# A change to a kernel

A Trainium2 kernel in Tile. Each change is traced through the code before it is run; then its result is given, and at the end why.

## The inputs

From the reference program:

~~~python
D_MODEL = 1024
BATCH = 1
SEQ = 256
DEPTH = 1
HEAD_DIM = 64
DIL_GROUPS = ((128, 1), (512, 4), (2048, 16))
A_HEADS_PER_GROUP = 4
A_HEADS = A_HEADS_PER_GROUP * len(DIL_GROUPS)
A_OUT = A_HEADS_PER_GROUP * HEAD_DIM
B_HEADS = 4
B_V_DIM = 2 * HEAD_DIM
B_OUT = B_HEADS * B_V_DIM
C_HEADS = 4
C_OUT = C_HEADS * HEAD_DIM
IDX_HEADS = 8
IDX_DIM = 64
TOPK_MAX = 256
D_FF = 2816
NUM_BUCKETS = 32
MAX_DISTANCE = 2048
BIAS_HEADS = A_HEADS + B_HEADS + C_HEADS
Q_BLOCK = 128
RMS_EPS = 1e-6
A_QKV_COLS = 3 * A_HEADS * HEAD_DIM
B_QK_COLS = 4 * B_HEADS * HEAD_DIM
B_V_COLS = B_HEADS * B_V_DIM
C_COLS = C_HEADS * HEAD_DIM + 2 * HEAD_DIM
IDX_COLS = IDX_HEADS * IDX_DIM + IDX_DIM + IDX_HEADS
GATE_COLS = 3 * D_MODEL
N_IN = A_QKV_COLS + B_QK_COLS + B_V_COLS + C_COLS + IDX_COLS + GATE_COLS
DEPTH_2 = 2
MEM_LEN = 256
MLA_HEADS = 8
MLA_NOPE = 64
MLA_ROPE = 32
MLA_V = 64
MLA_Q_RANK = 384
MLA_KV_RANK = 256
ROPE_BASE = 10000.0
NSA_HEADS = 8
NSA_KV_HEADS = 2
NSA_DH = 64
def setup_inputs(seed=0):
    out = dict(first_inputs(seed))
    for name, value in second_inputs(seed + 1).items():
        if name != "x":
            out[name + "_2"] = value
    return out
def setup_inputs(seed=0):
    import zlib
    import numpy as np
    out = dict(_drawn_inputs(seed))
    spreads = {}
    factors = {'diff_lambda': 6.145,
     'ffn2_norm': 3.001,
     'ln_in_g_2': 2.715,
     'ln_mem_g_2': 8.0,
     'ln_mem_b_2': 5.563,
     'mla_cq_g_2': 8.0,
     'mla_ckv_g_2': 8.0,
     'nsa_pe_k_2': 8.0,
     'nsa_w1_k_2': 3.304,
     'nsa_b1_k_2': 8.0,
     'nsa_w2_k_2': 3.446,
     'nsa_pe_v_2': 8.0,
     'nsa_b1_v_2': 8.0,
     'ffn_conv_b_2': 6.474}
    for name, (base, spread) in spreads.items():
        noise = np.random.default_rng([zlib.crc32(name.encode()), seed]).standard_normal(out[name].shape)
        drawn = base * np.exp(spread * noise) if base else spread * noise
        out[name] = __import__('jax').numpy.asarray(drawn.astype(out[name].dtype))
    for name, factor in factors.items():
        out[name] = (out[name] * factor).astype(out[name].dtype)
    return out
~~~

## The kernel

This version passes the check below. Parts that the changes do not touch are left out, as marked.

~~~python
import math
from contextlib import ExitStack
import numpy as np
import concourse.bacc as bacc
import concourse.bass as bass
import concourse.tile as tile
from concourse import bass_utils, mybir
F32 = mybir.dt.float32
F32R = mybir.dt.float32r
BF16 = mybir.dt.bfloat16
AF = mybir.ActivationFunctionType
ALU = mybir.AluOpType
AX = mybir.AxisListType.X
S = 256
D = 1024
DFF = 2816
NEG = -float(2.0 ** 100)
SENT = -3.0e38
ALPHA = 4.0 ** 0.25
DIL = ((128, 1), (512, 4), (2048, 16))
P = 128
NRAW, NSPLIT, NPT, CV = 2, 4, 4, 512
def cols(*rs):
    return np.concatenate([np.arange(a, b) for a, b in rs])
def weight_plan():
# ... lines 26 to 48 left out
    for l in range(2):
        L = str(l)
# ... lines 51 to 60 left out
        plan["up" + L] = ("ffn_w_up_2", l, [cols((j * P, j * P + P), (DFF + j * P, DFF + j * P + P)) for j in range(2, 22)], 8)
        plan["dn" + L] = ("ffn_w_down_2", l, [r(D)], 2)
    return plan
def pack_weight(inp, entry):
    src, layer, groups, kc = entry
    if isinstance(src, tuple):
        if src[0] == "|":
            w = np.concatenate([inp[s][layer] for s in src[1:]], axis=0)
        else:
            w = np.concatenate([inp[s][layer] for s in src], axis=1)
    else:
        w = inp[src][layer]
    nk = w.shape[0] // P
# ... lines 74 to 84 left out
VEC = ["ffn1_norm", "mix_norm", "ffn2_norm", "ln_in_g_2", "ln_in_b_2", "ln_mem_g_2", "ln_mem_b_2"]
VEC_L = ["ln1_g_2", "ln1_b_2", "ln2_g_2", "ln2_b_2", "ln3_g_2", "ln3_b_2"]
def rel_bucket(dist):
    n = np.maximum(dist, 0)
    nf = np.maximum(n, 1).astype(np.float32)
    large = 16 + (np.log(nf / np.float32(16)) / np.float32(math.log(128)) * np.float32(16)).astype(np.int32)
    return np.where(n < 16, n, np.minimum(large, 31))
def shape_constants():
# ... lines 93 to 99 left out
    for g, (w, d) in enumerate(DIL + ((S, 1),)):
        ok = (dist >= 0) & (dist <= w) & (dist % d == 0)
        onehot[rel_bucket(dist)[ok], g, u[ok]] = 1.0
        neg[4 * g:4 * g + 4 if g < 3 else 20, ~ok] = NEG
    c["onehot"] = onehot
    c["uneg"] = neg
# ... lines 106 to 167 left out
class Kern:
    def __init__(self, tc, ctx, a, where):
        self.tc, self.nc, self.a, self.where = tc, tc.nc, a, where
        nc = self.nc
        pool = lambda n, b=1, **k: ctx.enter_context(tc.tile_pool(name=n, bufs=b, **k))
# ... lines 173 to 178 left out
        self.X = [self.act.tile([P, D], F32, name=f"X{t}") for t in range(2)]
        self.xT = [self.act.tile([P, 8, S], F32R, name="xT" + x) for x in "hl"]
# ... lines 181 to 184 left out
        self.mhalf = self.cst.tile([P, 16], F32, name="mhalf")
# ... lines 186 to 188 left out
    def const(self, name, shape, dt, pool=None):
        t = (pool or self.cst).tile(shape, dt, name="c_" + name)
        self.nc.sync.dma_start(t, self.a["c_" + name])
        return t
    def acc(self, shape=(P, 512)):
        return self.ps.tile(list(shape), F32, name="acc", tag="acc", bufs=4)
    def mm(self, shape=(P, 512)):
        return self.ps.tile(list(shape), F32, name="mm", tag="mm", bufs=2)
    def tp(self, shape=(P, 512)):
        return self.ps.tile(list(shape), F32, name="tp", tag="tp", bufs=2)
    def small(self, n, name="sm"):
        return self.sm.tile([P, n], F32, name=name, tag=f"sm{n}")
    def later(self, f):
        if f is not None:
            self.deferred.append(f)
    def flush(self):
        fs, self.deferred = self.deferred, []
        for f in fs:
            f()
    def fill(self, n=1):
        for _ in range(n):
            if self.jobs:
                self.jobs.pop(0)()
    def weave(self, gens, fills=(), skew=0):
        gens, fills = list(gens), list(fills)
        total, done, used = 3 * len(gens), 0, 0
        live = []
        def stage(g):
            nonlocal done, used
            ok = next(g, None) is not None
            done += 1
            while used < len(fills) and used * total < done * len(fills):
                fills[used]()
                used += 1
            return ok
        for i in range(len(gens) + skew):
            if i < len(gens):
                stage(gens[i])
            if i >= skew:
                while stage(gens[i - skew]):
                    pass
        while used < len(fills):
            fills[used]()
            used += 1
    def piece(self, name, i, pool=None):
        nc = self.nc
        off, n, width = self.where[name][i]
        src = self.a["w_" + name]
        raw = self.wp.tile([P, 2048], F32, name="wraw", tag="wraw", bufs=NRAW)
        hi, lo = [(pool or self.wp).tile([P, 2048], F32R, name="w" + x, tag="w" + x, bufs=2 if pool else NSPLIT)
                  for x in ("hi", "lo")]
        nc.sync.dma_start(raw[:, :n], bass.AP(tensor=src.tensor, offset=src.offset + off, ap=[[n, P], [1, n]]))
        for j in range(0, n, CV):
            e = min(n, j + CV)
            self.split(hi[:, j:e], lo[:, j:e], raw[:, j:e])
        v = lambda z: z[:, :n].rearrange("p (c n) -> p c n", n=width)
        return v(hi), v(lo)
    def product(self, out, pairs, first=True, last=True):
        n = len(pairs)
        for i, (x, y) in enumerate(((0, 0), (0, 1), (1, 0))):
            for j, (L, R) in enumerate(pairs):
                self.nc.tensor.matmul(out, L[x], R[y], start=first and i == j == 0, stop=last and i == 2 and j == n - 1)
    def split(self, hi, lo, src):
        self.nc.scalar.activation(hi, src, AF.Copy)
        self.nc.vector.tensor_tensor(lo, src, hi, op=ALU.subtract)
    def gain(self, i):
        g = self.act.tile([P, D], F32, name="gain", tag="gain", bufs=2)
        v = self.a["vec"]
        self.nc.sync.dma_start(g, bass.AP(tensor=v.tensor, offset=v.offset + i * D, ap=[[0, P], [1, D]]))
        return g
    def power(self, src, scale, eps):
        n = src.shape[-1]
        v = self.small(n, "pv")
        self.nc.vector.tensor_scalar(v, src, scale, eps, op0=ALU.mult, op1=ALU.add)
        r = self.small(n, "pr")
        self.nc.gpsimd.tensor_tensor(r, v, self.mhalf[:, :n], op=ALU.pow)
        return r
    def rms_x(self, t, g):
        nc = self.nc
        xn = self.tmp.tile([P, D], F32, name="xn", tag="xn")
        ss = self.small(1, "ss")
        nc.scalar.activation(xn, self.X[t], AF.Square, accum_out=ss)
        r = self.power(ss, 1.0 / D, 1e-6)
        for j in range(2):
            sl = slice(j * 512, j * 512 + 512)
            nc.vector.scalar_tensor_tensor(xn[:, sl], self.X[t][:, sl], r, g[:, sl], op0=ALU.mult, op1=ALU.mult)
        return xn
    def layer_norm(self, x, g, b):
        nc = self.nc
        st = self.sm.tile([P, 2, 6], F32, name="st", tag="st")
        for j in range(2):
            nc.vector.bn_stats(st[:, j], x[:, j * 512:j * 512 + 512])
        mv = self.small(2, "mv")
        nc.vector.bn_aggr(mv, st)
        r = self.power(mv[:, 1:2], 1.0, 1e-5)
        for j in range(2):
            sl = slice(j * 512, j * 512 + 512)
            nc.vector.scalar_tensor_tensor(x[:, sl], x[:, sl], mv[:, 0:1], g[:, sl], op0=ALU.subtract, op1=ALU.mult)
            nc.vector.scalar_tensor_tensor(x[:, sl], x[:, sl], r, b[:, sl], op0=ALU.mult, op1=ALU.add)
        return x
    def transpose(self, src, n):
        p = self.tp((P, n, P))
        for c in range(n):
            self.nc.tensor.transpose(p[:, c], src[:, c * P:(c + 1) * P], self.ident)
        return p
    def to_xT(self, t, src, dst=None):
        hi, lo = self.half(dst or self.xT, t)
        for j in range(2):
            p = self.transpose(src[:, j * 512:j * 512 + 512], 4)
            self.split(hi[:, j * 4:j * 4 + 4], lo[:, j * 4:j * 4 + 4], p)
    def half(self, xT, t):
        return [z[:, :, t * P:t * P + P] for z in xT]
    def hand_over(self, srcs, fills=1, both=False):
        self.to_xT(0, srcs[0])
        self.fill(fills)
        if both:
            self.to_xT(1, srcs[1])
        else:
            self.later(lambda: self.to_xT(1, srcs[1]))
    def units(self, name, xT, evac, groups=None, kp=2, outer="g"):
        info = self.where[name]
        ws = {}
        def unit(g, t):
            for gg in ([g] if outer == "g" else range(len(info) // kp)):
                if gg not in ws:
                    ws[gg] = [self.piece(name, gg * kp + k) for k in range(kp)]
            w = ws[g]
            width = info[g * kp][2]
            kc = info[g * kp][1] // width
            ps = self.mm()
            for k in range(kp):
                self.product(ps[:, :width], [([z[:, k * kc + c, t * P:t * P + P] for z in xT], [z[:, c] for z in w[k]])
                                             for c in range(kc)], k == 0, k == kp - 1)
            self.flush()
            self.later(evac(g, t, ps[:, :width]))
        gs = range(len(info) // kp) if groups is None else groups
        order = [(g, t) for g in gs for t in range(2)] if outer == "g" else [(g, t) for t in range(2) for g in gs]
        return [lambda g=g, t=t: unit(g, t) for g, t in order]
    def unitsT(self, name, xT, evac, groups=None):
        def unit(g):
            w = self.piece(name, g)
            ps = self.mm((P, 2, S))
            for f in range(2):
                self.product(ps[:, f], [([z[:, k, f * P:f * P + P] for z in w], [z[:, k] for z in xT]) for k in range(8)])
            self.flush()
            self.later(evac(g, ps))
        return [lambda g=g: unit(g) for g in (range(len(self.where[name])) if groups is None else groups)]
    def run(self, us):
        for u in us:
            u()
    def down_units(self, name, hT, accs, wk):
        pieces = {}
        def run(t, i):
            if i not in pieces:
                pieces[i] = self.piece(name, i, wk)
            w = pieces[i]
            for n in range(2):
                self.product(accs[t][n], [(hT(t, i, c), [z[:, c, n * 512:n * 512 + 512] for z in w]) for c in range(2)],
                             i == 0, i == 10)
        return run
    def swiglu(self, f, wk, norm, extra={}):
        nc = self.nc
        accs = [[self.acc() for n in range(2)] for t in range(2)]
        H, W = {}, {}
        def up(t, i):
            if i not in W:
                W[i] = [self.piece(f + "_gu", i * 2 + k) for k in range(2)]
            w = W[i]
            ps = self.mm()
            for k in range(2):
                self.product(ps, [([z[:, 4 * k + c, t * P:t * P + P] for z in self.xT], [z[:, c] for z in w[k]])
                                  for c in range(4)], k == 0, k == 1)
            self.flush()
            th = wk.tile([P, 256], F32, name="th", tag="th")
            nc.scalar.activation(th, ps[:, :256], AF.Tanh, scale=0.5)
            h1 = wk.tile([P, 256], F32, name="h1", tag="h1")
            nc.vector.scalar_tensor_tensor(h1, th, 1.0, ps[:, :256], op0=ALU.add, op1=ALU.mult)
            h2 = wk.tile([P, 256], F32, name="h2", tag="h2")
            nc.vector.tensor_tensor(h2, h1, ps[:, 256:], op=ALU.mult)
            def turn():
                p = self.transpose(h2, 2)
                hh, hl = H[t, i] = [wk.tile([P, 2, P], F32R, name="h" + x, tag=f"h{x}{t}", bufs=3) for x in "hl"]
                self.split(hh, hl, p)
            self.later(turn)
        dn = self.down_units(f + "_dn", lambda t, i, c: [z[:, c] for z in H[t, i]], accs, wk)
        def resid(t):
            for n in range(2):
                sl = slice(n * 512, n * 512 + 512)
                nc.vector.scalar_tensor_tensor(self.X[t][:, sl], accs[t][n], 0.25, self.X[t][:, sl],
                                               op0=ALU.mult, op1=ALU.add)
            return norm(t)
        for i in range(11):
            up(0, i)
            up(1, i)
            if i in extra:
                extra[i]()
            if i:
                dn(0, i - 1)
                if i < 10:
                    dn(1, i - 1)
        self.flush()
        dn(0, 10)
        r0 = resid(0)
        dn(1, 9)
        dn(1, 10)
        return r0, resid(1)
    def softmax_rows(self, ps, n, p, sums):
        nc = self.nc
        nm = self.small(4, "nm")
        nc.vector.tensor_reduce(nm[:, :n], ps, axis=AX, op=ALU.max, negate=True)
        for h in range(n):
            nc.scalar.activation(p[:, h], ps[:, h], AF.Exp, bias=nm[:, h:h + 1], accum_out=sums[:, h:h + 1])
    def p_transposed(self, p, n, wk, on_act=False):
        nc = self.nc
        pt = wk.tile([P, 4, P], F32, name="pt", tag="pt", bufs=NPT)
        t = self.transpose(p, n)
        if on_act:
            nc.scalar.activation(pt[:, :n], t, AF.Copy)
        else:
            nc.vector.tensor_copy(pt[:, :n], t)
        return pt
    def qk_norm(self, ps, nh, wk):
        nc = self.nc
        q = wk.tile([P, 512], F32, name="qn", tag="w2k", bufs=4)
        w = q[:, :nh * 64].rearrange("p (h e) -> p h e", e=64)
        nc.scalar.activation(q[:, :nh * 64], ps, AF.Square)
        ss = self.small(8, "ss8")
        nc.vector.tensor_reduce(ss[:, :nh], w, axis=AX, op=ALU.add)
        r = self.power(ss[:, :nh], 1.0 / 64, 1e-6)
        nc.vector.tensor_tensor(w, ps.rearrange("p (h e) -> p h e", e=64), r[:, :, None].to_broadcast([P, nh, 64]),
                                op=ALU.mult)
        return q
    def bias_tables(self, wk):
        nc = self.nc
        rb = wk.tile([32, 20], F32, name="rb")
        nc.sync.dma_start(rb, self.a["rel_bias"])
        big = wk.tile([P, 8, 384], F32, name="big", tag="late")
        oh = big[:32, :4]
        nc.sync.dma_start(oh, self.a["c_onehot"])
        self.udram = self.tc.dram_tile([20, 384], F32, name="udram")
        for i, (lo, hi) in enumerate(((0, 4), (4, 8), (8, 12), (12, 20))):
            p = self.tp()
            nc.tensor.matmul(p[:hi - lo, :384], rb[:, lo:hi], oh[:, i], start=True, stop=True)
            u, n = big[:8, 4 + i % 2], big[:8, 6 + i % 2]
            nc.sync.dma_start(n[:hi - lo], self.a["c_uneg"][lo:hi])
            nc.vector.tensor_tensor(u[:hi - lo], p[:hi - lo, :384], n[:hi - lo], op=ALU.add)
            nc.sync.dma_start(self.udram[lo:hi], u[:hi - lo])
    def bias_load(self, wk, sets):
        nc = self.nc
        u = self.udram
        hi = wk.tile([P, 6, S], F32R, name="bhi", tag="bhi")
        lo = wk.tile([P, 6, S], F32R, name="blo", tag="blo")
        at = 0
        for first, step, n in sets:
            raw = self.tmp.tile([P, 4, S], F32, name="hraw", tag="xn")
            nc.sync.dma_start(raw[:, :n], bass.AP(tensor=u.tensor, offset=u.offset + first * 384,
                                                  ap=[[1, P], [step * 384, n], [1, S]]))
            self.split(hi[:, at:at + n], lo[:, at:at + n], raw[:, :n])
            at += n
        return hi, lo
    def bias_mm(self, ps, b):
        nc = self.nc
        nc.tensor.matmul(ps, self.flip, b[0], start=True, stop=False)
        nc.tensor.matmul(ps, self.flip, b[1], start=False, stop=False)
    def mixer_setup(self, wk):
        nc, a = self.nc, self.a
        flip = self.const("flip", [P, P], F32, wk)
        self.flip = wk.tile([P, P], F32R, name="flipr")
        nc.vector.tensor_copy(self.flip, flip)
        self.causal = self.const("causal", [P, S], F32, wk)
        qkg = self.qkg = wk.tile([P, 7], F32, name="qkg")
        nc.sync.dma_start(qkg, a["qkg"])
        nc.vector.tensor_scalar(qkg[:, 0:6:2], qkg[:, 0:6:2], 0.125, None, op0=ALU.mult)
        nc.vector.tensor_scalar(qkg[:, 6:7], qkg[:, 6:7], 0.8, None, op0=ALU.mult)
        dl = wk.tile([P, 512], F32, name="dl", tag="w2k", bufs=4)
        d = a["dlam"]
        nc.sync.dma_start(dl[:, :S], bass.AP(tensor=d.tensor, offset=d.offset, ap=[[0, P], [1, S]]))
        dp = dl[:, 256:384].rearrange("p (i e) -> p i e", i=2)
        dv = dl[:, :256].rearrange("p (i j e) -> p i j e", i=2, j=2)
        nc.vector.tensor_tensor(dp, dv[:, :, 0], dv[:, :, 1], op=ALU.mult)
        de = wk.tile([P, 2], F32, name="de")
        nc.vector.tensor_reduce(de, dp, axis=AX, op=ALU.add)
        nc.scalar.activation(de, de, AF.Exp)
        nlam = self.nlam = wk.tile([P, 1], F32, name="nlam")
        nc.vector.tensor_tensor(nlam, de[:, 1:2], de[:, 0:1], op=ALU.subtract)
        nc.vector.tensor_scalar(nlam, nlam, -(0.8 - 0.6 * math.exp(0.0)), None, op0=ALU.add)
        self.bias_tables(wk)
    def mixer(self, wk, norm):
        nc, a = self.nc, self.a
        xT, qkg = self.xT, None
        cb = wk.tile([P, 8, S], F32, name="cb", tag="cb")
        widx = wk.tile([P, 2, 8], F32, name="widx")
        va = wk.tile([P, 2, 768], F32, name="va")
        vb = wk.tile([P, 2, 512], F32, name="vb")
        vc = wk.tile([P, 2, 64], F32, name="vc")
        oa = wk.tile([P, 2, 256], F32, name="oa")
        oc = wk.tile([P, 2, 256], F32, name="oc")
        th = wk.tile([P, 2, 2 * D], F32, name="th")
        selb = [wk.tile([P, S], BF16, name=f"selb{t}") for t in range(2)]
        def scaled(dst, src, c):
            nc.scalar.activation(dst, src, AF.Identity, scale=self.qkg[:, c:c + 1])
        def ev_idx(g_, t, ps):
            q = wk.tile([P, 512], F32, name="qi", tag="w2k", bufs=4)
            nc.scalar.activation(q, ps, AF.Copy)
            def turn():
                p = self.transpose(q, 4)
                nc.vector.tensor_copy(cb[:, 0:4, t * P:t * P + P], p)
            return turn
        def ev_c(g_, t, ps):
            q = self.qk_norm(ps[:, :320], 5, wk)
            dup = wk.tile([P, 4, 64], F32, name="dup", tag="dup")
            nc.vector.tensor_copy(dup[:, 0:2], q[:, None, 256:320].to_broadcast([P, 2, 64]))
            nc.vector.tensor_copy(dup[:, 2:4], ps[:, None, 320:384].to_broadcast([P, 2, 64]))
            nc.vector.tensor_copy(vc[:, t], ps[:, 384:448])
            nc.vector.tensor_copy(widx[:, t], ps[:, 448:456])
            def turn():
                p = self.tp((P, 4, P))
                for c in range(2):
                    nc.tensor.transpose(p[:, c], q[:, c * P:c * P + P], self.ident)
                    nc.tensor.transpose(p[:, 2 + c], dup[:, 2 * c:2 * c + 2], self.ident)
                sl = slice(t * P, t * P + P)
                scaled(cb[:, 5:7, sl], p[:, 0:2], 4)
                scaled(cb[:, 7, sl], p[:, 2], 5)
                nc.vector.tensor_copy(cb[:, 4, sl], p[:, 3])
            return turn
        def ev_aqk(g_, t, ps):
            q = self.qk_norm(ps, 8, wk)
            def turn():
                p = self.transpose(q, 4)
                sl = slice(t * P, t * P + P)
                nq = min(max(6 - 4 * g_, 0), 4)
                if nq:
                    scaled(qka[:, g_ * 4:g_ * 4 + nq, sl], p[:, :nq], 0)
                if nq < 4:
                    nc.vector.tensor_scalar(qka[:, g_ * 4 + nq:g_ * 4 + 4, sl], p[:, nq:], self.qkg[:, 1:2], None,
                                            op0=ALU.mult)
            return turn
        def ev_v(g_, t, ps):
            dst = (va[:, t, :512], va[:, t, 512:], vb[:, t])[g_]
            nc.scalar.activation(dst, ps, AF.Copy)
        def nk(t):
            return (256, 0) if t else (128, 128)
        def index(t):
            n, c0 = nk(t)
            nh = 512 // n
            w = wk.tile([P, S], F32, name="sc", tag="sc", bufs=2)[:, :n]
            for k0 in range(0, 4, nh):
# ... lines 536 to 541 left out
                for i in range(2):
                    r = wk.tile([P, 512], F32, name="rl", tag="w2k", bufs=4).rearrange("p (c k) -> p c k", k=n)
                    nc.scalar.activation(r, pss[i], AF.Relu, scale=0.125 * 8 ** -0.5)
                    for c in range(nh):
                        k = 2 * (k0 + c) + i
                        nc.vector.scalar_tensor_tensor(w, r[:, c], widx[:, t, k:k + 1],
                                                       self.causal[:, c0:] if k == 0 else w, op0=ALU.mult, op1=ALU.add)
                yield 1
            for i in range(8):
# ... lines 551 to 554 left out
        def attend_c(t, bias):
# ... lines 556 to 566 left out
            for i in range(2):
                p = wk.tile([P, 512], F32, name="pc", tag="w2k", bufs=4)
# ... lines 569 to 584 left out
        def attend_a(s0, t, bias):
            n, c0 = nk(t)
            banks = [(0, 2), (2, 3)] if t else [(0, 3)]
            pss = [[], []]
            for g0, g1 in banks:
# ... lines 590 to 599 left out
            for i in range(2):
                pr = self.tmp.tile([P, D], F32, name="pa", tag="xn")
# ... lines 602 to 633 left out
        qka = wk.tile([P, 12, S], F32, name="qka", tag="late")
        idx[1]()
        self.run(self.units("in_c", xT, ev_c))
        fills = self.units("in_aqk", xT, ev_aqk) + self.units("in_v", xT, ev_v)
        self.run(fills[:2])
        self.weave([index(0), index(1)], fills[2:5])
        bias = [b[:, :4] for b in self.bias_load(wk, [(16, 1, 4)])]
        self.weave([attend_c(0, bias), attend_c(1, bias)], fills[5:])
        bt = wk.tile([P, 8, S], F32, name="bt", tag="cb")
        def ev_bqk(g_, t, ps):
            q = self.qk_norm(ps, 8, wk)
            def turn():
                p = self.transpose(q, 4)
                scaled(bt[:, g_ * 4:g_ * 4 + 4, t * P:t * P + P], p, 2 + g_)
            return turn
        late = {}
        def ev_gate(g_, t, ps):
            i, n = divmod(g_, 2)
            dst = late["y"][:, t, n * 512:n * 512 + 512] if i == 2 else th[:, t, i * D + n * 512:i * D + n * 512 + 512]
            nc.scalar.activation(dst, ps, AF.Tanh, scale=0.5)
        fills = self.units("in_bqk", xT, ev_bqk) + self.units("in_gate", xT, ev_gate)
# ... lines 655 to 659 left out
        l = wk.tile([P, 3 * D], F32, name="late", tag="late")
        ob = l[:, :D].rearrange("p (t c) -> p t c", t=2)
        y = late["y"] = l[:, D:].rearrange("p (t c) -> p t c", t=2)
        def attend_b(h0, t, bias):
# ... lines 664 to 675 left out
            for i in range(2):
                p = wk.tile([P, 512], F32, name="pb", tag="w2k", bufs=4)
# ... lines 678 to 696 left out
        def turn_ac(t):
            hi, lo = self.half(xT, t)
            p = self.tp((P, 4, P))
            for c in range(2):
                nc.tensor.transpose(p[:, c], oa[:, t, c * P:c * P + P], self.ident)
                nc.tensor.transpose(p[:, 2 + c], oc[:, t, c * P:c * P + P], self.ident)
            self.split(hi[:, 0:4], lo[:, 0:4], p)
        def branch_ac(n, t):
            if n not in wac:
                wac[n] = self.piece("br_ac", n)
            yy = y[:, t, n * 512:n * 512 + 512]
            for i in (1, 0):
# ... lines 709 to 711 left out
                if i == 1:
                    nc.vector.scalar_tensor_tensor(yy, yy, 1.0, ps, op0=ALU.add, op1=ALU.mult)
                else:
                    ta = th[:, t, n * 512:n * 512 + 512]
                    nc.vector.scalar_tensor_tensor(ta, ta, 1.0, ps, op0=ALU.add, op1=ALU.mult)
                    nc.gpsimd.tensor_tensor(yy, yy, ta, op=ALU.add)
        def turn_b(t):
            hi, lo = self.half(xT, t)
            sq = wk.tile([P, 512], F32, name="sq", tag="w2k", bufs=4)
# ... lines 721 to 726 left out
            def turn():
                p = self.transpose(ob[:, t], 4)
                g = self.qkg[:, 6:7]
                nc.scalar.activation(hi[:, 4:8], p, AF.Identity, scale=g)
                nc.vector.scalar_tensor_tensor(lo[:, 4:8], p, g, hi[:, 4:8], op0=ALU.mult, op1=ALU.subtract)
# ... lines 732 to 735 left out
        def branch_b(n, t):
            if n not in wb:
                wb[n] = self.piece("br_b", n)
            yy = y[:, t, n * 512:n * 512 + 512]
            ps = self.mm()
            self.product(ps, [([z[:, 4 + c, t * P:t * P + P] for z in xT], [z[:, c] for z in wb[n]]) for c in range(4)])
            self.flush()
            b = th[:, t, D + n * 512:D + n * 512 + 512]
            nc.vector.scalar_tensor_tensor(b, b, 1.0, ps, op0=ALU.add, op1=ALU.mult)
            nc.vector.tensor_tensor(yy, yy, b, op=ALU.add)
# ... lines 746 to 756 left out
        def ev(n, t, ps):
            xs = self.X[t][:, n * 512:n * 512 + 512]
            nc.vector.scalar_tensor_tensor(xs, ps, 0.5, xs, op0=ALU.mult, op1=ALU.add)
            if n == 1:
                res.append(norm(t))
# ... lines 762 to 766 left out
        self.to_xT(1, y[:, 1])
        self.run(us[1:])
        return res
    def out_norm(self, name, add, norm):
        res = []
        def ev(n, t, ps):
            add(t, n, ps, self.X[t][:, n * 512:n * 512 + 512])
            if n == 1:
                res.append(norm(t))
        self.run(self.units(name, self.xT, ev))
        return res
    def layer_params(self, l, wk):
        nc = self.nc
        lp = wk.tile([P, 263], F32, name="lp")
        nc.sync.dma_start(lp, self.a["lpar"][l][:, :263])
        self.cqg, self.ckvg, self.b1 = lp[:, 0:3], lp[:, 3:5], lp[:, 5:7]
        self.pe = lp[:, 7:71].rearrange("p (s h i) -> p s h i", s=2, h=2)
        self.w2k, self.w2v = lp[:, 71:199], lp[:, 199:263]
    def memory_units(self, l, memT, wk):
        nc = self.nc
        kv = self.kv[l] = self.tc.dram_tile([P, 8, 512], F32, name=f"kv{l}")
        def keep(i, ps):
            s = wk.tile([P, 512], F32, name="kvs", tag="kvs", bufs=2)
            nc.scalar.activation(s, ps, AF.Copy)
            nc.sync.dma_start(kv[:, i], s)
        us = self.unitsT(f"xk{l}", memT, lambda g, ps: keep(g, ps.rearrange("p f s -> p (f s)")))
        return us + self.units(f"xv{l}", memT, lambda g, t, ps: keep(4 + 2 * t + g, ps))
    def nsa_mla(self, l, wk, fills):
        nc, a = self.nc, self.a
# ... lines 796 to 799 left out
        nqT = wk.tile([P, 4, S], F32, name="nqT")
        skT = [wk.tile([P, S], F32, name=f"skT{i}") for i in range(2)]
        sv = [wk.tile([P, 2, P], F32, name=f"sv{i}") for i in range(2)]
        cT = wk.tile([P, 2, 5, S], F32R, name="cT", tag="ct")
        cT = [cT[:, x] for x in range(2)]
        kr = wk.tile([P, 2, 32], F32, name="kr")
        gate = wk.tile([P, 2, 24], F32, name="gate")
        kc2 = wk.tile([P, 2, 2, 15, 16], F32, name="kc2", tag="kc")
        om = [self.tmp.tile([P, D], F32, name="om", tag="xn") for t in range(2)]
        def rotate(dst, src, t, nh):
            C = rope[:, t, None, 0:32].to_broadcast([P, nh, 32])
            m = wk.tile([P, 4, 32], F32, name="rot", tag="rot", bufs=2)[:, :nh]
            w = wk.tile([P, 4, 32], F32, name="rot2", tag="rot2", bufs=2)[:, :nh]
            nc.vector.tensor_tensor(w, src, C, op=ALU.mult)
            for i in range(2):
                sn = rope[:, t, None, 32 + i * 16:48 + i * 16].to_broadcast([P, nh, 16])
                nc.vector.tensor_tensor(m[:, :, i * 16:i * 16 + 16], src[:, :, 16 - i * 16:32 - i * 16], sn, op=ALU.mult)
            nc.vector.tensor_tensor(dst, w, m, op=ALU.add)
        def latent(t, ps, n, g, c0):
            q = wk.tile([P, 512], F32, name="lat", tag="w2k", bufs=4)
# ... lines 820 to 823 left out
            def turn():
                p = self.transpose(q, n)
                for c in range(n):
                    hi, lo = [z[:, c0 + c, t * P:t * P + P] for z in cT]
                    nc.scalar.activation(hi, p[:, c], AF.Identity, scale=g[:, c:c + 1])
                    nc.vector.scalar_tensor_tensor(lo, p[:, c], g[:, c:c + 1], hi, op0=ALU.mult, op1=ALU.subtract)
            return turn
        def ev_tok(g, t, ps):
            if g == 0:
                nc.scalar.activation(sv[0][:, t], ps[:, 384:512], AF.Copy)
                return latent(t, ps[:, :384], 3, self.cqg, 0)
            turn = latent(t, ps[:, :256], 2, self.ckvg, 3)
            nc.scalar.activation(sv[1][:, t], ps[:, 288:416], AF.Copy)
            nc.scalar.activation(gate[:, t], ps[:, 416:440], AF.Tanh, scale=0.5)
            rotate(kr[:, t:t + 1], ps[:, None, 256:288], t, 1)
            nc.vector.tensor_scalar(gate[:, t], gate[:, t], 0.5, 0.5, op0=ALU.mult, op1=ALU.add)
            return turn
        def ev_fea(g, ps):
            if g in (1, 2):
                nc.scalar.activation(nqT[:, 2 * (g - 1):2 * g], ps, AF.Copy, scale=0.125)
            elif g == 3:
                for i in range(2):
                    nc.scalar.activation(skT[i], ps[:, i], AF.Copy)
            else:
                for s in range(2):
                    for gg in range(2):
# ... lines 850 to 855 left out
        def ev_uq(g, t, ps):
            if t == 0:
                qT[g] = wk.tile([96, 4, S], F32, name="qT", tag="qT")
            q = wk.tile([P, 4, 96], F32, name="q96", tag="q96", bufs=3)
# ... lines 860 to 862 left out
            def turn():
                p = self.tp((96, 4, P))
                for h in range(4):
                    nc.tensor.transpose(p[:, h], q[:, h], self.ident)
                nc.scalar.activation(qT[g][:, :, t * P:t * P + P], p, AF.Copy, scale=96 ** -0.5)
            return turn
        wkv = []
        def ukv(g, t):
            if not wkv:
                wkv.append(self.piece(f"ukv{l}", 0))
            w = wkv[0]
            if t == 0:
                kT[g] = wk.tile([96, 4, S], F32, name="kT", tag="kT")
                vm[g] = wk.tile([P, 2, 4, 64], F32, name="vm", tag="vm")
# ... lines 877 to 880 left out
            k = wk.tile([P, 4, 96], F32, name="k96", tag="q96", bufs=3)
# ... lines 882 to 885 left out
            def turn():
                p = self.tp((96, 4, P))
                for h in range(4):
                    nc.tensor.transpose(p[:, h], k[:, h], self.ident)
                nc.vector.tensor_copy(kT[g][:, :, t * P:t * P + P], p)
            self.later(turn)
        def pv(o, pt, nh, n, v):
            for h in range(nh):
                for k in range(n // P):
                    nc.tensor.matmul(o[:, h], pt[:, h * (n // P) + k], v(k, h), start=k == 0, stop=k == n // P - 1)
        def attend_mla(g, t, h0):
            n = 256 if t else 128
            nh = 512 // n
            ps = self.acc((P, nh, n))
# ... lines 900 to 902 left out
            p = wk.tile([P, 512], F32, name="pm", tag="w2k", bufs=4)
# ... lines 904 to 915 left out
        def weigh(t, o, f, r0, nh, first):
            dst = om[t][:, 512:].rearrange("p (g r e) -> p g r e", g=2, e=64)[:, :, r0:r0 + nh]
            fb = f[:, :, :, None].to_broadcast([P, 2, nh, 64])
            if first:
                nc.vector.tensor_tensor(dst, o, fb, op=ALU.mult)
            else:
                m = wk.tile([P, 512], F32, name="wo", tag="w2k", bufs=4)
                m = m[:, :nh * P].rearrange("p (g r e) -> p g r e", g=2, e=64)
                nc.vector.tensor_tensor(m, o, fb, op=ALU.mult)
                nc.gpsimd.tensor_tensor(dst, dst, m, op=ALU.add)
        def gates(t, b, r0, nh):
            return gate[:, t].rearrange("p (g r b) -> p b g r", g=2, b=3)[:, b, :, r0:r0 + nh]
        def attend_nsa(t, r0, b):
            n, c0 = (256, 0) if t else (128, 128)
            nh = 512 // n
            pss = [self.acc((P, nh, n)) for i in range(2)]
# ... lines 932 to 942 left out
            for i in range(2):
                p = wk.tile([P, 512], F32, name="pm", tag="w2k", bufs=4)
# ... lines 945 to 957 left out
        def compress():
            hid = wk.tile([P, 2, 2, 16], F32, name="hid")
            tmp = wk.tile([P, 2, 2, 16], F32, name="hidt")
            raw = wk.tile([32, 2, P], F32, name="hraw")
            nc.vector.memset(hid, 0.0)
            for s in range(2):
                w1 = self.wp.tile([P, 2048], F32, name="w1", tag="wraw", bufs=NRAW)
# ... lines 965 to 983 left out
            kcmp = wk.tile([P, 2, 16], F32, name="kcmp")
            nc.vector.tensor_copy(kcmp, ps)
            rep = wk.tile([P, 2, 4, 16], F32, name="rep")
# ... lines 987 to 990 left out
            vbd = wk.tile([P, 8, 64], F32, name="vbd", tag="kc")
            nc.vector.tensor_tensor(vbd, ps[:, None, :].to_broadcast([P, 8, 64]),
                                    self.misc[:, 2:10, None].to_broadcast([P, 8, 64]), op=ALU.mult)
            cmp["k"], cmp["v"] = kcmp, vbd
        def attend_cmp(t):
            kcmp, vbd = cmp["k"], cmp["v"]
            pss = [self.acc((P, 4, 16)) for i in range(2)]
            for i in range(2):
                nc.tensor.matmul(pss[i], self.identb, self.alicmp[:, t, 4 * i:4 * i + 4], start=True, stop=False)
            for r in range(4):
                for i in range(2):
                    sl = slice(i * 64, i * 64 + 64)
                    nc.tensor.matmul(pss[i][:, r], nqT[sl, r, t * P:t * P + P], kcmp[sl, i], start=False, stop=r == 3)
            nm = self.small(8, "nmc")
            p = wk.tile([P, 8, 16], F32, name="pcm", tag="pcm", bufs=2)
            for i in range(2):
                nc.vector.tensor_reduce(nm[:, 4 * i:4 * i + 4], pss[i], axis=AX, op=ALU.max)
                nc.vector.tensor_tensor(p[:, 4 * i:4 * i + 4], pss[i],
                                        nm[:, 4 * i:4 * i + 4, None].to_broadcast([P, 4, 16]), op=ALU.subtract)
            nc.scalar.activation(p, p, AF.Exp)
            f = self.small(8, "fc")
            nc.vector.tensor_reduce(f, p, axis=AX, op=ALU.add)
            nc.vector.reciprocal(f, f)
            f3 = f.rearrange("p (g r) -> p g r", g=2)
            nc.vector.scalar_tensor_tensor(f3, f3, self.misc[:, t:t + 1], gates(t, 0, 0, 4), op0=ALU.mult, op1=ALU.mult)
            yield 1
            pt = self.p_transposed(p.rearrange("p h n -> p (h n)"), 1, wk)
            yield 1
            o = self.tp()
            nc.tensor.matmul(o, pt[:, 0], vbd, start=True, stop=True)
            weigh(t, o.rearrange("p (g r e) -> p g r e", g=2, e=64), f3, 0, 4, False)
        self.run(self.units(f"tok{l}", xT, ev_tok))
        fea = self.unitsT(f"fea{l}", xT, ev_fea)
        uq = self.units(f"uq{l}", cT, ev_uq, kp=1)
        self.run(fea)
        self.run(uq[:2])
        ukv(0, 0)
        ukv(0, 1)
        self.flush()
        fills = list(fills)
        half = len(fills) // 2
        self.weave([attend_nsa(1, 0, 0), attend_mla(0, 0, 0), compress(), attend_nsa(1, 2, 0), attend_mla(0, 1, 0),
                    attend_nsa(0, 0, 0), attend_mla(0, 1, 2)], fills[:half], skew=1)
        self.run(uq[2:])
        ukv(1, 0)
        ukv(1, 1)
        self.flush()
        self.weave([attend_cmp(0), attend_nsa(0, 0, 1), attend_mla(1, 0, 0), attend_cmp(1), attend_nsa(1, 0, 1),
                    attend_mla(1, 1, 0), attend_nsa(1, 2, 1), attend_mla(1, 1, 2)], fills[half:], skew=1)
        return om
    def memory_attend(self, l, wk, fills):
        nc, xT = self.nc, self.xT
        kv = wk.tile([P, 8, 512], F32, name="kv")
        nc.sync.dma_start(kv, self.kv[l])
        kT = kv[:, :4].rearrange("p g (f s) -> p (g f) s", f=2)
        v = kv[:, 4:].rearrange("p (t g) n -> p t (g n)", t=2)
        qT = wk.tile([P, 8, S], F32, name="xqT")
        us = self.unitsT(f"xq{l}", xT, lambda g, ps: nc.scalar.activation(qT[:, 2 * g:2 * g + 2], ps, AF.Copy,
                                                                          scale=0.0625) and None)
        def attend(h0, t):
            ps = self.acc((P, 2, S))
            for h in range(2):
                for c in range(2):
                    k = 2 * (h0 + h) + c
                    nc.tensor.matmul(ps[:, h], qT[:, k, t * P:t * P + P], kT[:, k], start=c == 0, stop=c == 1)
            p = wk.tile([P, 2, S], F32, name="px", tag="w2k", bufs=4)
            sums = self.small(4, "sums")
            self.softmax_rows(ps, 2, p, sums)
            ri = self.small(4, "ri")
            nc.vector.reciprocal(ri[:, :2], sums[:, :2])
            for h in range(2):
                nc.vector.tensor_scalar(p[:, h], p[:, h], ri[:, h:h + 1], None, op0=ALU.mult)
            yield 1
            pt = self.p_transposed(p.rearrange("p h k -> p (h k)"), 4, wk)
            yield 1
            o = self.tp((P, 4, P))
            for h in range(2):
                for c in range(2):
                    for k in range(2):
                        nc.tensor.matmul(o[:, 2 * h + c], v[:, k, ((h0 + h) * 2 + c) * P:((h0 + h) * 2 + c) * P + P],
                                         pt[:, 2 * h + k], start=k == 0, stop=k == 1)
            hi, lo = self.half(xT, t)
            self.split(hi[:, h0 * 2:h0 * 2 + 4], lo[:, h0 * 2:h0 * 2 + 4], o)
        self.run(us[:3])
        self.weave([attend(0, 0), attend(0, 1), attend(2, 0), attend(2, 1)], us[3:] + list(fills), skew=1)
    def conv_ffn(self, l, cw, wk, norm):
        nc, xT = self.nc, self.xT
        accs = [[self.acc() for n in range(2)] for t in range(2)]
        H = {}
        def ev(j, ps):
            us = [wk.tile([P, S], F32, name=n, tag=n) for n in ("ug", "ua")]
            for f, u in ((1, us[0]), (0, us[1])):
                c = 22 * f + j
                nc.scalar.activation(u, ps[:, f], AF.Identity, scale=cw[:, 2, c:c + 1], bias=cw[:, 3, c:c + 1])
            for f, u in ((1, us[0]), (0, us[1])):
                c = 22 * f + j
                for d in (1, 2):
                    nc.vector.scalar_tensor_tensor(u[:, d:], ps[:, f, :S - d], cw[:, 2 - d, c:c + 1], u[:, d:],
                                                   op0=ALU.mult, op1=ALU.add)
            ug, ua = us
            th = wk.tile([P, S], F32, name="th", tag="th")
            nc.scalar.activation(th, ug, AF.Tanh, scale=0.5)
            nc.vector.scalar_tensor_tensor(ug, th, 1.0, ug, op0=ALU.add, op1=ALU.mult)
            nc.gpsimd.tensor_tensor(ua, ua, ug, op=ALU.mult)
            hh, hl = H[j] = [wk.tile([P, S], F32R, name="h" + x, tag="h" + x, bufs=6) for x in "hl"]
            nc.scalar.activation(hh, ua, AF.Copy)
            nc.gpsimd.tensor_tensor(hl, ua, hh, op=ALU.subtract)
        dn = self.down_units(f"dn{l}", lambda t, i, c: [z[:, t * P:t * P + P] for z in H[2 * i + c]], accs, wk)
        def resid(t):
            for n in range(2):
                xs = self.X[t][:, n * 512:n * 512 + 512]
                nc.vector.scalar_tensor_tensor(xs, xs, ALPHA, accs[t][n], op0=ALU.mult, op1=ALU.add)
            return norm(t)
        turned = [self.tp((P, 2, S)) for j in range(2)]
        def ev_x(g_, t, ps):
            u = wk.tile([P, 512], F32, name="ux", tag="ux")
            nc.scalar.activation(u, ps, AF.Copy)
            def turn():
                for j in range(2):
                    for f in range(2):
                        c = (2 * f + j) * P
                        nc.tensor.transpose(turned[j][:, f, t * P:t * P + P], u[:, c:c + P], self.ident)
                    if t == 1:
                        ev(j, turned[j])
            return turn
        up = self.unitsT(f"up{l}", xT, lambda g, ps: ev(g + 2, ps))
        self.run(self.units(f"ux{l}", xT, ev_x))
        for i in range(1, 11):
            up[2 * i - 2]()
            up[2 * i - 1]()
            if i > 1:
                dn(0, i - 2)
                dn(1, i - 2)
        dn(0, 9)
        dn(0, 10)
        r0 = resid(0)
        dn(1, 9)
        dn(1, 10)
        return r0, resid(1)
def deep(nc):
    return lambda t, n, ps, xs: nc.vector.scalar_tensor_tensor(xs, xs, ALPHA, ps, op0=ALU.mult, op1=ALU.add)
def program(tc, a, where, out, upto=99):
    nc = tc.nc
    with ExitStack() as ctx:
        K = Kern(tc, ctx, a, where)
        def rms(i):
            g = K.gain(i)
            return lambda t: K.rms_x(t, g)
        def ln(i):
            g, b = K.gain(i), K.gain(i + 1)
            return lambda t: K.layer_norm(K.X[t], g, b)
        def stop(n):
            if upto == n:
                K.flush()
                for t in range(2):
                    nc.sync.dma_start(out[t], K.X[t])
            return upto <= n
        g = K.gain(0)
        K.hand_over([K.rms_x(t, g) for t in range(2)])
        with tc.tile_pool(name="f1", bufs=2) as wk:
            K.hand_over(K.swiglu("ffn1", wk, rms(1)))
        if stop(1):
            return
        with tc.tile_pool(name="mx", bufs=1) as wk:
            K.hand_over(K.mixer(wk, rms(2)))
        if stop(2):
            return
        b2 = ctx.enter_context(tc.tile_pool(name="b2", bufs=1))
        K.rope = K.const("rope", [P, 2, 64], F32, b2)
        K.misc = K.const("misc", [P, 10], F32, b2)
        K.alibi = K.const("alibi", [P, 8, S], BF16, b2)
        K.alicmp = K.const("alicmp", [P, 2, 8, 16], BF16, b2)
        K.maskb = K.const("maskb", [P, S], BF16, b2)
        K.kv = {}
        memT = [b2.tile([P, 8, S], F32R, name="mT" + x) for x in "hl"]
        with tc.tile_pool(name="f2", bufs=2) as wk:
            g, b = K.gain(5), K.gain(6)
            extra = {}
            for t in range(2):
                m = K.tmp.tile([P, D], F32, name="mem", tag="xn")
                nc.sync.dma_start(m, a["mem"][t])
                extra[2 * t + 1] = lambda m=m: K.layer_norm(m, g, b)
                extra[2 * t + 2] = lambda t=t, m=m: K.to_xT(t, m, memT)
            mem = [K.memory_units(l, memT, b2) for l in range(2)]
            K.jobs = mem[0]
            if upto == 3:
                K.swiglu("ffn2", wk, lambda t: None, extra)
                stop(3)
                return
            K.hand_over(K.swiglu("ffn2", wk, ln(3), extra))
        if stop(4):
            return
        for l in range(2):
            with tc.tile_pool(name=f"nm{l}", bufs=1) as w:
                keep = 0 if l == 0 else 1
                fills = K.jobs[:len(K.jobs) - keep]
                K.jobs = K.jobs[len(fills):] or mem[1]
                om = K.nsa_mla(l, w, fills)
                K.to_xT(0, om[0])
                K.later(lambda: K.to_xT(1, om[1]))
                K.hand_over(K.out_norm(f"out{l}", deep(nc), ln(7 + 6 * l)), both=True)
            if stop(5 + 3 * l):
                return
            with tc.tile_pool(name=f"xa{l}", bufs=1) as w:
                K.memory_attend(l, w, [])
                K.hand_over(K.out_norm(f"xo{l}", deep(nc), ln(9 + 6 * l)))
            if stop(6 + 3 * l):
                return
            with tc.tile_pool(name=f"ff{l}", bufs=2) as w:
                cw = w.tile([P, 4, 44], F32, name="cw", bufs=1)
                nc.sync.dma_start(cw, a["lpar"][l][:, 263:439])
                nc.vector.tensor_scalar(cw[:, :, :22], cw[:, :, :22], 0.5, None, op0=ALU.mult)
                if l == 0:
                    K.hand_over(K.conv_ffn(l, cw, w, ln(11)))
                else:
                    norm = ln(17)
                    def last(t):
                        norm(t)
                        nc.sync.dma_start(out[t], K.X[t])
                    K.conv_ffn(l, cw, w, last)
            if l == 0 and stop(7):
                return
def build(arrays, where, upto=99):
    nc = bacc.Bacc("TRN2", target_bir_lowering=False, num_devices=1)
    a = {k: nc.dram_tensor(k, v.shape, mybir.dt.from_np(v.dtype), kind="ExternalInput").ap() for k, v in arrays.items()}
    out = nc.dram_tensor("out", (2, P, D), F32, kind="ExternalOutput").ap()
    with tile.TileContext(nc) as tc:
        program(tc, a, where, out, upto)
    return nc
def kernel(**inputs):
    inp = {k: np.asarray(v) for k, v in inputs.items()}
    arrays, where = pack(inp)
    nc = build(arrays, where)
    res = bass_utils.run_bass_kernel_spmd(nc, [arrays], core_ids=[0])
    return res.results[0]["out"].reshape(1, S, D)
~~~

## The check

Each version is built for the chip and then run in the instruction-level simulator with its race detector on. The run must end, and the outputs must be finite and agree with the reference within bounds. A version can fail by a data race, a semaphore race, a deadlock, NaN or inf, wrong values, a read of memory that it has not written, or a refusal by the build. The simulator fills memory that was never written with NaN and refuses most reads of bytes that still belong to an earlier tile. Tile gives a tile its slot at its first write; tiles of one tag take their slots in the order in which the code first writes them, while other ready work may be reordered; a deadlock over slots is found when the kernel is built. The race detector takes semaphore waits and drains, with what follows from them, as order. Queue order serves between TensorE's matmuls and transposes, except in the row-tile case below; on another engine it does not order a compute instruction's write after an earlier compute instruction's read, whatever the distance. It also counts as data races, when nothing orders them, two engines on one PSUM bank and 32-partition quadrant, reads included; two matmuls from different row tiles of one tiling mode into one bank and quadrant; and two Pool instructions in which different Q7 cores both read or both write the same 16 partitions, the cores being counted from each operand's start partition. A wait on an engine's compute instruction covers its earlier compute instructions. Most reads of SBUF or PSUM bytes last written under another tensor's name are refused, padding included.

## Change 1, to the kernel above

~~~diff
--- before.py
+++ after.py
@@ -1182,7 +1182,7 @@
             return
         for l in range(2):
             with tc.tile_pool(name=f"nm{l}", bufs=1) as w:
-                keep = 0 if l == 0 else 1
+                keep = 0 if l == 0 else 2
                 fills = K.jobs[:len(K.jobs) - keep]
                 K.jobs = K.jobs[len(fills):] or mem[1]
                 om = K.nsa_mla(l, w, fills)
~~~

### Trace

1. The diff has one hunk. For `l == 1`, `keep` goes from 1 to 2. It changes how `K.jobs` is split between `fills` for `nsa_mla` and the jobs run later by `fill`. The units involved use tags `wraw`, `whi`/`wlo` (bufs `NSPLIT` = 2), PSUM tag `mm` (bufs 2), `kvs` (bufs 2) and the DRAM tile `kv1`.

2. Size and order of a job list. `memory_units` returns the `unitsT(xk)` list plus the `units(xv)` list.
 - `keep(g, ...)` writes `kv[:, 0..3]` for xk, since `kT = kv[:, :4]`.
 - `keep(4 + 2 * t + g, ps)` writes slots 4..7 for xv, ordered `(g, t)` = (0,0), (0,1), (1,0), (1,1).
 - That gives 8 jobs: xk0..xk3, then xv into slots 4, 6, 5, 7. The xk and xv entries of `weight_plan` are left out; the counts follow from the `[P, 8, 512]` shape.

3. `fill` calls by hand. `hand_over` runs `self.fill(fills)` with `fills=1`.
 - After ffn2, `K.jobs = mem[0]` and one job is popped, leaving 7.
 - At `l = 0`, `keep = 0`, so `fills` takes all 7, and `K.jobs[7:] or mem[1]` gives `mem[1]` with 8 jobs.
 - Three hand-overs follow in layer 0 (`out0`, `xo0`, `conv_ffn`). They pop xk0, xk1, xk2 of layer 1, leaving 5: xk3, xv(0,0), xv(0,1), xv(1,0), xv(1,1).

4. Layer 1 before the change. `fills = K.jobs[:4]` and `K.jobs = [xv(1,1)]`. The `hand_over(out_norm("out1"), both=True)` pops that last job, so all eight slots of `kv1` are written before `memory_attend(1, ...)`.

5. Layer 1 after the change. `fills = K.jobs[:3]` = xk3, xv(0,0), xv(0,1), and `K.jobs` = [xv(1,0), xv(1,1)]. In `nsa_mla`, `half = 3 // 2 = 1`, so the first weave gets one fill and the second gets two. The closing `while used < len(fills)` runs any that remain. Slots 3, 4 and 6 are written.

6. Does the `out1` hand-over run both kept jobs? `both=True` only affects `to_xT(1, ...)`, and `fills` stays 1. One pop runs xv(1,0), which writes slot 4 + 0 + 1 = 5. Slot 7 has no writer yet.

7. Who reads slot 7, and when? `memory_attend` opens with `nc.sync.dma_start(kv, self.kv[l])`, copying the whole `[P, 8, 512]` DRAM tile. It is called as `K.memory_attend(l, w, [])`, with no fills. The writer `nc.sync.dma_start(kv[:, i], s)` for i = 7 comes only at the `xo1` hand-over, later in program order. Tile orders that store after the load as write-after-read, so no race arises. The load reads 128 × 512 × 4 = 262,144 bytes of `kv1` that nothing has written.

8. Where those bytes go. `v = kv[:, 4:].rearrange("p (t g) n -> p t (g n)", t=2)` places slot 7 at `v[:, 1, 512:1024]`. In `attend(2, t)` the matmul takes `v[:, k, ((h0 + h) * 2 + c) * P: ...]` with indices 4..7, i.e. columns 512..1023, and k = 1 hits slot 7. If the copy is let through with NaN fill, NaN reaches this matmul's operand.

9. Could a slot deadlock stop the build first? xv(1,0) loads `ws[1]`, two pieces holding both `whi` and both `wlo` slots, and xv(1,1) reads them again. Before the change, xv(1,0) ran in `nsa_mla` and xv(1,1) after `out_norm("out1")`, with the `out1` pieces allocated in between. With two slots that pattern would deadlock in the passing code, which is a disagreement to resolve.

10. Resolving step 9. `units` defaults to `kp=2` and `ws` caches per group, so the passing code held group 1 across the `out1` pieces under the count of step 2. With `NSPLIT` = 2 this cannot pass, so a count is rechecked. Layer 0 pops: `out0`, `xo0`, `ff0` give three. The mixer and ffn1 hand-overs precede `K.jobs = mem[0]`. An xk `unitsT` unit fills `(P, 2, S)` = 512 columns, so four units stand. Eight jobs less three leaves five.

11. Order inside `out_norm`: `units(name, xT, ev)` runs out1 groups 0 and 1, four pieces under tag `whi` in `self.wp`. `piece` uses `bufs=2 if pool else NSPLIT`, which is 2 either way only if `NSPLIT` = 2. The line `NRAW, NSPLIT, NPT, CV = 2, 4, 4, 512` gives `NSPLIT` = 4, correcting steps 1 and 9. With four slots, two held leave two free, and the passing code rotates through them.

12. After the change, group 1 holds two of four slots from the `out1` hand-over to the `xo1` hand-over. In between, `xq1` units need one piece each and `xo1` groups need two each, which fits the two free slots. The old code passed with the same load during `out1`, and slots come from a free pool at first write, so no cycle forms.

13. Ranking. A slot deadlock is unlikely by step 12. The read of unwritten `kv1[:, 7]` is certain on every schedule and is met at the DMA load in layer 1, ahead of any NaN use. The forecast is a read of never-written memory, with NaN as the alternative report if the DRAM copy is not refused.

Verdict before the run: it reads memory that it has not written, or goes out of bounds (chance of passing: 2 in 100).

### Result

The version produced NaN or inf.

~~~text
NonfiniteError: kv1_4323 has 65536 nan elements, 12.5%
~~~

## Trying a fix

Steps 6 and 7 found it. In `kv1_4323`, 65536 elements are 128 × 512, one of the eight slots, hence 12.5%: slot 7. The `out1` hand-over must pop both kept jobs before `memory_attend` loads the tile, so it takes the count from `keep`.

~~~diff
--- before.py
+++ after.py
@@ -1189,5 +1189,5 @@
                 K.to_xT(0, om[0])
                 K.later(lambda: K.to_xT(1, om[1]))
-                K.hand_over(K.out_norm(f"out{l}", deep(nc), ln(7 + 6 * l)), both=True)
+                K.hand_over(K.out_norm(f"out{l}", deep(nc), ln(7 + 6 * l)), fills=keep or 1, both=True)
             if stop(5 + 3 * l):
                 return
~~~

With `keep` at 2, the hand-over after `out1` runs xv(1,0) and xv(1,1), filling slots 5 and 7 before the load. Layer 0 still pops one job, so the later counts stand. The two units share one pair of pieces and run side by side, within four `whi` and `wlo` slots, two `mm` banks and two `kvs` buffers. The later `fill` finds an empty list and does nothing. A slot problem in the reordered weaves is the remaining small risk. Chance of passing: 95 in 100.

The patched version passed the check.

The pass confirms that both kept jobs finish before the load in `memory_attend`; the patched version was not run on a chip. It cures the fault: `keep` stays 2, and only the pop count at one hand-over changes. It gives up the filler job at the `xo1` hand-over. "must pop both kept jobs" is too strong: another pop before `memory_attend` would also fill slot 7.

## Why change 1 failed

The deciding rule comes from the code: `hand_over` runs `self.fill(fills)`, one job by default, and one hand-over stands between the split of `K.jobs` and the whole-tile load. In the passing kernel one kept job met that one pop. A chip would be harmed too (not run): the matmuls of `attend(2, t)` take slot 7 whatever DRAM held.

The trace in hindsight. Step 7 found the cause, with step 6 counting the pop; step 7's 262,144 bytes are the message's elements at four bytes each. Step 8 traced where the values would go. Step 13 ranked a refused read first, yet the unwritten DRAM slot was reported as NaN in `kv1` itself.

False: step 1, "bufs `NSPLIT` = 2"; step 9, "two pieces holding both `whi` and both `wlo` slots"; step 10, "With `NSPLIT` = 2". `NSPLIT` is 4, so two of four slots are held; step 11 corrected this.

Step 2 rested on left-out `weight_plan` entries; 12.5% agrees with one missing slot of eight. The failing version got past the build, so the slot deadlock that step 12 weighed did not occur; the patched version passed with both kept jobs run at the `out1` hand-over.

To carry over. When a change holds back more deferred jobs, count the jobs that the `fill` calls pop between the split and the first read of the tile those jobs write; each held job that writes a part which that read takes must have run before it. A never-written part of a DRAM tile copied by DMA showed here as NaN in that tile.
